# A change to a kernel

A Trainium2 kernel in raw Bass. Each change is traced through the code before it is run; then its result is given, and at the end why.

## The inputs

From the reference program:

~~~python
D_MODEL = 1024
BATCH = 1
SEQ = 256
DEPTH = 2
N_A = DEPTH // 2
N_B = DEPTH - N_A
D_FF = 2816
D_RNN = 1280
N_GATE_BLOCKS = 5
GATE_BW = D_RNN // N_GATE_BLOCKS
CONV_WIDTH = 4
LRU_C = 8.0
N_HEADS = 16
HEAD_DIM = D_MODEL // N_HEADS
DILATION_PAIRS = ((128, 1), (512, 4), (2048, 16))
N_GROUPS = len(DILATION_PAIRS)
DEEPNORM_ALPHA = float((2 * DEPTH) ** 0.25)
DEEPNORM_BETA = float((8 * DEPTH) ** -0.25)
LN_EPS = 1e-5
NEG_INF = -1e30
N_META = 16
CHUNK = 128
PAD = (-N_META) % CHUNK
RET_HEADS = 4
RET_DK = 48
RET_DV = 96
RET_QK = RET_HEADS * RET_DK
RET_W = RET_HEADS * RET_DV
POOL_WINDOWS = (2, 4, 8, 16)
POOL_GROUP = 64
POOL_W = len(POOL_WINDOWS) * POOL_GROUP
FOX_HEADS = 6
FOX_DH = 64
FOX_W = FOX_HEADS * FOX_DH
D_MIX = RET_W + POOL_W + FOX_W
IN_SPLITS = (RET_QK, RET_QK, RET_W, RET_W, POOL_W, FOX_W, FOX_W, FOX_W, FOX_HEADS)
D_IN = sum(IN_SPLITS)
D_FF_2 = -(-8 * D_MODEL // (3 * 256)) * 256
ROPE_BASE = 10000.0
NEG_INF_2 = -1e30
def setup_inputs(seed=0):
    out = dict(first_inputs(seed))
    for name, value in second_inputs(seed + 1).items():
        if name != "x":
            out[name + "_2"] = value
    return out
def setup_inputs(seed=0):
    import zlib
    import numpy as np
    out = dict(_drawn_inputs(seed))
    spreads = {}
    factors = {'rg_conv_b': 5.294,
     'rg_gate_b': 8.0,
     'ln_emb_g_2': 5.212,
     'ln_emb_b_2': 5.05,
     'ret_gn_g_2': 8.0,
     'ln1_g_2': 3.87,
     'ln1_b_2': 3.765,
     'ln2_g_2': 4.111,
     'ln2_b_2': 3.903}
    for name, (base, spread) in spreads.items():
        noise = np.random.default_rng([zlib.crc32(name.encode()), seed]).standard_normal(out[name].shape)
        drawn = base * np.exp(spread * noise) if base else spread * noise
        out[name] = __import__('jax').numpy.asarray(drawn.astype(out[name].dtype))
    for name, factor in factors.items():
        out[name] = (out[name] * factor).astype(out[name].dtype)
    return out
~~~

## The kernel

This version passes the check below. Parts that the changes do not touch are left out, as marked.

~~~python
import numpy as np
import concourse.bass as bass
from concourse import mybir
P = 128
D = 1024
KD = D // P
SEQ = 256
META = 16
TOK = SEQ + META
FF = 2816
KF = FF // P
HALF_F = KF // 2
# ... lines 13 to 31 left out
SLOTS = 4
AHEAD = 2
# ... lines 34 to 50 left out
N_PAR = C_BF + LAYERS_2
# ... lines 52 to 61 left out
class Stage:
    def __init__(self, name, chunks, tiles, units):
        self.name, self.chunks, self.tiles, self.units = name, chunks, tiles, units
        self.cols = tiles * P
        self.n0 = self.u0 = 0
def plan():
# ... lines 68 to 76 left out
    for st in s:
        st.n0, st.u0 = n, u
        n += st.chunks
        u += st.units
    for a, b in zip(s, s[1:]):
        a.next = b
    s[-1].next = None
    return s
def build(nc, x_in, meta_in, par_in, con_in, bias_in, con2_in, poolw_in, weights, out):
# ... lines 86 to 88 left out
    stages = plan()
    by_name = {st.name: st for st in stages}
# ... lines 91 to 114 left out
    con = place("con", [3 * P])
    ident, ones_d, ones_head = con[:, 0:P], con[:, P:2 * P], con[:, 2 * P:3 * P]
    par = place("par", [N_PAR])
    ab = place("ab", [N_LN * KD])
    eps = place("eps", [1])
# ... lines 120 to 124 left out
    spare = place("spare", [1])
# ... lines 126 to 167 left out
    w_a = place("w_a", [2, POOL_PAD + TOK])
    w_b = place("w_b", [2, POOL_PAD + TOK])
    std4 = place("std4", [TOK])
    cursor[0] = hhi_at + 10 * TOK * 4
    s_fox = place("s_fox", [2, FOX_SCORES])
    pT_fox = place("pT_fox", [2, KEYS_ALL])
    dg_fox = place("dg_fox", [2, 3, P])
    nmax_f = place("nmax_f", [2, 3])
    den_f = place("den_f", [2, 3])
    rden_f = place("rden_f", [2, 3])
    assert cursor[0] <= hlo_at
    cursor[0] = hlo_at + 10 * TOK * 4
    rot_in = place("rot_in", [4, TOK])
    rot = place("rot", [4, TOK])
    rtmp = place("rtmp", [2, TOK])
    sqh = place("sqh", [2, TOK])
    assert cursor[0] <= hlo_at + KF * TOK * 4
    psum = nc.psum_tensor("psum", [P, 8, 512], fp32)
    ps = psum.__enter__()
    sems = []
    def sem(name):
# ... lines 189 to 194 stand in the diff
    raw_landed = [sem(f"raw_landed{i}") for i in range(SLOTS)]
    w_hi_done = sem("w_hi_done")
    w_lo_done = sem("w_lo_done")
    chunk_used = sem("chunk_used")
    acc_free = sem("acc_free")
    x_hi_done = sem("x_hi_done")
    x_ready = sem("x_ready")
    ax_done = sem("ax_done")
    gate_done = sem("gate_done")
    h_hi_done = sem("h_hi_done")
    h_ready = sem("h_ready")
    mean_done = sem("mean_done")
    shift_done = sem("shift_done")
    shifted = sem("shifted")
    ax_shifted = sem("ax_shifted")
    xc_done = sem("xc_done")
    sums_done = sem("sums_done")
    stat_done = sem("stat_done")
    msq_done = sem("msq_done")
    sq_done = sem("sq_done")
    var_ready = sem("var_ready")
# ... lines 216 to 223 left out
    par_done = sem("par_done")
# ... lines 225 to 277 left out
    def steps(eng, count, body, start=0, done=0):
        full = (count - AHEAD) // SLOTS
        for s in range(SLOTS * done, SLOTS * start):
            body(s // SLOTS, s % SLOTS)
        if full - start > 1:
            with eng.Fori(start, full) as i:
                for j in range(SLOTS):
                    body(i, j)
        else:
            full = start
        for s in range(SLOTS * full, count):
            body(s // SLOTS, s % SLOTS)
    def at(st, i, j):
        return SLOTS * i + (st.n0 + j), (st.n0 + j) % SLOTS, i + (st.n0 + j) // SLOTS
    def ahead(st, i, j):
        cols = st.cols
        if isinstance(i, int) and SLOTS * i + j + AHEAD >= st.chunks:
            if st.next is None:
                return None
            cols = st.next.cols
        return *at(st, i, j + AHEAD), cols
    norms = [("out0", SEQ, "x"), ("rg_out", SEQ, "x"), ("out1", SEQ, "x"), ("out2", SEQ, "x"),
             ("o", SEQ, "x"), ("out3", SEQ, "y"), ("emb", TOK, "x"), ("mixo0", TOK, "x"),
             ("out4", TOK, "x"), ("mixo1", SEQ, "x"), ("out5", SEQ, "y")]
    norm_no = {name: n for n, (name, _, _) in enumerate(norms)}
    version, versions = {"start": 0}, 1
    for name, _, kind in norms:
        if kind == "x":
            version[name] = versions
            versions += 1
    tok0 = lambda T: TOK - T
    x_of = {}
    now = "start"
    for st in stages:
        x_of[st.name] = version[now]
        if st.name in norm_no:
            now = st.name if st.name in version else "emb"
    tokens = {st.name: SEQ if st.n0 < by_name["mix0"].n0 or st.n0 > by_name["mix1"].n0 else TOK for st in stages}
# ... lines 316 to 329 stand in the diff
                sp.wait_ge(w_lo_done, n - SLOTS + 1)
            sp.dma_start(raw[slot][:, 0:st.cols], weights[st.name][SLOTS * i + j]).then_inc(raw_landed[slot], 16)
        for st in stages:
            start = 0
# ... lines 334 to 339 stand in the diff
                sp.wait_ge(h_ready, KF + KR)
                sp.dma_start(dist[:, :], bias_in).then_inc(bias_landed, 16)
            if st.name == "out3":
                sp.wait_ge(at_ready, PAIRS)
                sp.dma_start(con2[:, :], con2_in).then_inc(con2_landed, 16)
                sp.dma_start(poolw[:, :, :, ], poolw_in).then_inc(con2_landed, 16)
            full = st.chunks // SLOTS
            if full - start > 1:
                with sp.Fori(start, full) as i:
                    for j in range(SLOTS):
                        load(st, i, j)
            else:
                full = start
            for s in range(SLOTS * full, st.chunks):
                load(st, s // SLOTS, s % SLOTS)
        for k in range(KD):
            sp.wait_ge(y_done, KD + k + 1)
            sp.dma_start(out[:, k, :], r[:, k, META:TOK]).then_inc(out_landed, 16)
        sp.wait_ge(out_landed, 16 * KD)
    @block.tensor
    def _(pe):
        def products(slot, tile, hi, lo, bank, T, start, stop):
            w = slice(tile * P, (tile + 1) * P)
# ... lines 363 to 375 left out
        def first_two(st):
            T = tokens[st.name]
            for j in range(2):
                pe.wait_ge(w_lo_done, st.n0 + j + 1)
            for k in range(KD):
                pe.wait_ge(x_ready, KD * x_of[st.name] + k + 1)
                for j in range(2):
                    last = products((st.n0 + j) % SLOTS, k, *x_tile(k, T), j, T, k == 0, k == KD - 1)
                    if k == KD - 1:
                        last.then_inc(chunk_used, 1)
        def all_from_x(st, behind):
            pe.wait_ge(acc_free, st.u0)
            first_two(st)
            for j in range(2, SLOTS):
                from_x(st, 0, j, j, behind(0, j))
            steps(pe, st.chunks, lambda i, j: from_x(st, i, j, j, behind(i, j)), start=1, done=1)
        def from_h(st, i, j, tiles, ready=None):
            T = tokens[st.name]
            t = slice(h_at(st), h_at(st) + T)
            n, slot, _ = at(st, i, j)
            pe.wait_ge(acc_free, SLOTS * i + (st.u0 + j - 3))
            pe.wait_ge(w_lo_done, n + 1)
            for k in range(tiles):
                if ready and j == 0 and isinstance(i, int) and i == 0:
                    ready(k)
                last = products(slot, k, h_hi[:, k, t], h_lo[:, k, t], j, T, k == 0, k == tiles - 1)
            last.then_inc(chunk_used, 1)
            shift(st, i, j)
# ... lines 404 to 409 stand in the diff
            st = by_name[f"in{f}"]
            all_from_x(st, lambda i, j: 2 * i + (st.u0 + j // 2 - 1))
            so = by_name[f"out{f}"]
            T = tokens[so.name]
            pe.wait_ge(acc_free, so.u0)
            def half(i, j):
                n, slot, _ = at(so, i, j)
                if j % 2 == 0:
                    pe.wait_ge(acc_free, 2 * i + (so.u0 + j // 2 - 1))
                pe.wait_ge(w_lo_done, n + 1)
                for t in range(HALF_F):
                    k = (j % 2) * HALF_F + t
                    if t == 0 or k >= KF - 2:
                        pe.wait_ge(h_ready, h_base[f] + (HALF_F if k == 0 else KF - 2 if t == 0 else k + 1))
                    last = products(slot, t, h_hi[:, k, 0:T], h_lo[:, k, 0:T], j // 2, T, k == 0, k == KF - 1)
                last.then_inc(chunk_used, 1)
                shift(so, i, j)
            steps(pe, so.chunks, half, start=1)
        def layer_norm(name):
            n = norm_no[name]
            T = norms[n][1]
            t = slice(tok0(T), TOK)
# ... lines 432 to 441 left out
            if name == "emb":
# ... lines 443 to 452 left out
            else:
# ... lines 454 to 457 left out
                pe.wait_ge(acc_free, by_name[name].u0 + by_name[name].units)
# ... lines 459 to 468 left out
        def recurrent():
            st = by_name["rg_u"]
            all_from_x(st, lambda i, j: SLOTS * i + (st.u0 + j - 3))
            sg = by_name["rg_gate"]
# ... lines 473 to 482 left out
            sy = by_name["rg_y"]
            pe.wait_ge(acc_free, sy.u0)
            steps(pe, sy.chunks, lambda i, j: from_x(sy, i, j, j, SLOTS * i + (sy.u0 + j - 3)))
            so = by_name["rg_out"]
            pe.wait_ge(acc_free, so.u0)
            steps(pe, so.chunks, lambda i, j: from_h(so, i, j, KR, ready=lambda k: pe.wait_ge(h_ready, KF + k + 1)))
        def keys_values():
            st = by_name["kv"]
# ... lines 491 to 497 left out
        def attention():
            st = by_name["q"]
# ... lines 500 to 506 left out
            def scores(a):
                hp, rows = a // 2, slice(HD * (a % 2), HD * (a % 2 + 1))
# ... lines 509 to 528 left out
            def values(a):
# ... lines 530 to 534 left out
                col = slice(HD * a, HD * (a + 1))
# ... lines 536 to 556 left out
            so = by_name["o"]
            steps(pe, so.chunks, lambda i, j: from_h(so, i, j, KD, ready=lambda k: pe.wait_ge(at_ready, k + 1)))
        def hybrid(l):
            st = by_name[f"mix{l}"]
# ... lines 561 to 568 left out
            def token_tiles(t):
                return slice(t * P, min((t + 1) * P, TOK))
            def fox_scores(h):
                rows = slice(HD * (h % 2), HD * (h % 2 + 1))
# ... lines 573 to 577 left out
                for q, (bank, c, n) in enumerate(((2, 0, P), (2, P, 2 * P), (3, 0, TOK))):
                    o = ps[0:P if q < 2 else META, bank, c:c + n]
                    nc.tensor.matmul(o, qf[rows, h // 2, token_tiles(q)], kf[rows, h // 2, 0:n], start=True, stop=False)
                    sel = con2[LOGIT_ROW:LOGIT_ROW + FOX_HEADS, B_SEL + h * P:B_SEL + h * P + (P if q < 2 else META)]
                    last = nc.tensor.matmul(o, sel, frow[LOGIT_ROW:LOGIT_ROW + FOX_HEADS, 1, 0:n], start=False, stop=True)
                last.then_inc(scored, 1)
            def fox_transposed(h):
# ... lines 585 to 587 left out
                for k in range(3):
                    for q in range(k, 3):
                        m = P if q < 2 else META
                        kn = P if k < 2 else META
# ... lines 592 to 595 left out
            def by_values(o, v, col, weights_t):
                for k in range(3):
                    kn = P if k < 2 else META
# ... lines 599 to 601 left out
            def fox_values(h):
# ... lines 603 to 607 left out
                by_values(o, vf_tok, slice(HD * h, HD * (h + 1)), pT_fox[:, h % 2, :]).then_inc(pv_done, 1)
            def transposes(src, tiles, dst_bank):
                for t in range(3):
                    for m in range(tiles):
                        last = nc.tensor.transpose(ps[0:P if t < 2 else META, dst_bank[t][0], dst_bank[t][1] + m * P:dst_bank[t][1] + (m + 1) * P],
# ... lines 613 to 634 left out
            def ret_scores(h):
                n = RET_HEADS * l + h
                rows = slice(32 * h, 32 * h + 32)
                if h >= 2:
                    pe.wait_ge(ret_d, n - 1)
                for k in range(3):
                    kn = P if k < 2 else META
                    o = ps[0:kn, 3 + h % 2, KEY_AT[k]:KEY_AT[k] + KEY_COLS[k]]
                    for half in range(2):
                        last = nc.tensor.matmul(o, rot[rows, 2 + half, token_tiles(k)], rot[rows, half, k * P:TOK],
                                                start=half == 0, stop=half == 1)
                last.then_inc(ret_s, 1)
            def ret_values(h):
# ... lines 648 to 651 left out
                by_values(acc(out_bank[h], 512), vr_tok, slice(P * h, P * (h + 1)), s_fox[:, h % 2, 0:KEYS_ALL]).then_inc(ret_o, 1)
# ... lines 653 to 659 left out
            pe.wait_ge(vt2_copied, 4 * l + 4)
            for m in range(2):
                last = nc.tensor.matmul(acc((2, 5)[m], TOK), poolw[:, l, m, :], w_b[:, m, POOL_PAD:], start=True, stop=True)
            last.then_inc(pool_mm, 1)
            for h in range(RET_HEADS):
                n = RET_HEADS * l + h
                pe.wait_ge(ret_osb, n + 1)
                nc.tensor.matmul(acc(out_bank[h], TOK), ones_head, osb[:, h, :], start=True, stop=True).then_inc(ret_mean, 1)
            for h in range(RET_HEADS):
                n = RET_HEADS * l + h
                pe.wait_ge(ret_sq, n + 1)
                last = nc.tensor.matmul(ps[0:RET_HEADS, 3, 0:TOK], con2[:, B_HEAD + RET_HEADS * h:B_HEAD + RET_HEADS * (h + 1)],
                                        sqh[:, h % 2, :], start=h == 0, stop=h == RET_HEADS - 1)
                last.then_inc(ret_var, 1)
            pe.wait_ge(ret_rstd, l + 1)
            for h in range(RET_HEADS):
                nc.tensor.matmul(acc(out_bank[h], TOK), con2[0:RET_HEADS, B_EXP + h * P:B_EXP + (h + 1) * P],
                                 std4[0:RET_HEADS, :], start=True, stop=True).then_inc(ret_bc, 1)
            so = by_name[f"mixo{l}"]
            def mixed(k):
                if k < RET_HEADS:
                    pe.wait_ge(ret_ready, RET_HEADS * l + k + 1)
# ... lines 682 to 688 stand in the diff
        layer_norm("rg_out")
        ffn(1)
        layer_norm("out1")
        keys_values()
        ffn(2)
        layer_norm("out2")
        attention()
        layer_norm("o")
        ffn(3)
        layer_norm("out3")
        layer_norm("emb")
        for l in range(LAYERS_2):
            hybrid(l)
            layer_norm(f"mixo{l}")
            ffn(4 + l)
            layer_norm(f"out{4 + l}")
    @block.scalar
    def _(act):
        own = [0]
        def link(ins):
            own[0] += 1
            ins.then_inc(act_step, 1)
            act.wait_ge(act_step, own[0])
        def round_chunk(n, slot, rnd, cols):
            act.wait_ge(raw_landed[slot], 16 * rnd + 16)
            if not isinstance(n, int) or n >= SLOTS:
# ... lines 715 to 734 stand in the diff
            def step(i, j):
                round_ahead(st, i, j)
                if j % 2 == 0:
                    p = 2 * i + j // 2
# ... lines 739 to 749 stand in the diff
            T = tokens[st.name]
            t = slice(tok0(T), TOK)
            if isinstance(i, int) and i + j == 0:
                return
            if isinstance(i, int) and i + j == 1:
                act.wait_ge(shifted, shifts_before(st) + 1)
                nc.scalar.activation(sq[:, 0, t], r[:, 0, t], ACT.Square).then_inc(sq_done, 1)
            act.wait_ge(acc_free, i + (st.u0 + j + 1))
            nc.scalar.activation(sq[:, i + j, t], r[:, i + j, t], ACT.Square).then_inc(sq_done, 1)
# ... lines 759 to 764 stand in the diff
            n = norm_no[name]
# ... lines 766 to 776 stand in the diff
                if kind == "x":
                    nc.scalar.activation(x_hi[:, k, t], r[:, k, t], ACT.Identity, bias=b(k)).then_inc(x_hi_done, 1)
                else:
                    nc.scalar.activation(r[:, k, t], r[:, k, t], ACT.Identity, bias=b(k)).then_inc(y_done, 1)
            if name == "out3":
                for k in range(KD):
                    act.wait_ge(shifted, n + 1 + k + 1)
                    nc.scalar.activation(sq[:, k, :], r[:, k, :], ACT.Square).then_inc(sq_done, 1)
            if kind == "x":
                for k in range(KD):
                    nc.scalar.activation(ax[:, k, t], r[:, k, t], ACT.Identity, scale=ALPHA,
                                         bias=ab[:, KD * n + k:KD * n + k + 1]).then_inc(ax_done, 1)
        def recurrent():
            st = by_name["rg_u"]
            col = lambda c, k: par[:, c + k:c + k + 1]
            for s in range(KR):
                round_ahead(st, s // SLOTS, s % SLOTS)
                act.wait_ge(chunk_used, st.n0 + s + 1)
                if s == 0:
                    act.wait_ge(pad_zero, 1)
                if s >= 2:
                    act.wait_ge(conv_done, s - 1)
# ... lines 799 to 802 left out
            sg = by_name["rg_gate"]
            act.wait_ge(spc_done, 1)
            for b in range(GATE_BLOCKS):
                round_ahead(sg, b // SLOTS, b % SLOTS)
                act.wait_ge(chunk_used, sg.n0 + b + 1)
# ... lines 808 to 819 left out
            sy = by_name["rg_y"]
            for s in range(KR):
# ... lines 822 to 824 left out
                act.wait_ge(chunk_used, sy.n0 + s + 1)
# ... lines 826 to 828 left out
            for half in range(2):
                c = slice(5 * half, 5 * half + 5)
                act.wait_ge(v_arg, 5 * half + 5)
                nc.scalar.activation(tnh[:, c, :], tnh[:, c, :], ACT.Sqrt).then_inc(v_root, 1)
            act.wait_ge(acc_free, sy.u0 + KR)
            for half in range(2):
                c = slice(5 * half, 5 * half + 5)
                nc.scalar.activation(ybr[:, c, :], ybr[:, c, :], ACT.Gelu_apprx_tanh).then_inc(gelu_done, 1)
            squares(by_name["rg_out"])
        def keys_values():
            st = by_name["kv"]
            for s in range(2 * KD):
                round_ahead(st, s // SLOTS, s % SLOTS)
                act.wait_ge(chunk_used, st.n0 + s + 1)
# ... lines 843 to 845 left out
            for t in range(2):
                for half in range(2):
                    nc.scalar.activation(v_tok[:, t, 512 * half:512 * half + 512], ps[:, 4 + 2 * t + half, :],
                                         ACT.Copy).then_inc(v_copied, 1)
        def attention():
            st = by_name["q"]
            def query(s):
                round_ahead(st, s // SLOTS, s % SLOTS)
                act.wait_ge(chunk_used, st.n0 + s + 1)
# ... lines 855 to 892 left out
            squares(by_name["o"])
        def hybrid(l):
            st = by_name[f"mix{l}"]
            f0 = FOX_HEADS * l
            lr = slice(LOGIT_ROW, LOGIT_ROW + FOX_HEADS)
            def tile(s):
                round_ahead(st, s // SLOTS, s % SLOTS)
                act.wait_ge(chunk_used, st.n0 + s + 1)
                src = acc(s % 2, TOK)
                if s == 0:
                    bf = par[lr, C_BF + l:C_BF + l + 1]
# ... lines 904 to 924 left out
            def exps(h):
                act.wait_ge(nmax_done, HEADS + f0 + h + 1)
                b = h % 2
                for q, (c, n) in enumerate(((0, P), (P, 2 * P), (3 * P, TOK))):
                    m = P if q < 2 else META
# ... lines 930 to 932 left out
            def copy_transposed(h):
# ... lines 934 to 938 left out
                nc.scalar.activation(pT_fox[0:META, h % 2, KEY_AT[2]:], ps[0:META, 4, KEY_AT[2]:KEYS_ALL], ACT.Copy).then_inc(pT_copied, 1)
# ... lines 940 to 942 left out
            def copy_values(n, dst, banks, cols):
                act.wait_ge(vt2_done, 2 * l + n + 1)
                for t in range(2):
                    ins = nc.scalar.activation(dst[:, t, 0:cols], ps[:, banks[t], 0:cols], ACT.Copy)
                    if t:
                        ins.then_inc(vt2_copied, 1)
                nc.scalar.activation(dst[0:META, 2, 0:cols], ps[0:META, banks[2], 0:cols], ACT.Copy).then_inc(vt2_copied, 1)
# ... lines 950 to 958 left out
                copy_transposed(h)
            tile(WIN_TILES - 1)
            round_output(2)
            copy_values(1, vr_tok, (6, 7, 2), RET_HEADS * P)
            act.wait_ge(acc_free, st.u0 + st.units)
            nc.scalar.activation(gsb[:, :, :], gsb[:, :, :], ACT.Silu).then_inc(silu2, 1)
            out_bank = (0, 1, 6, 7)
            for h in range(RET_HEADS):
                act.wait_ge(ret_o, RET_HEADS * l + h + 1)
                nc.scalar.activation(osb[:, h, :], acc(out_bank[h], TOK), ACT.Copy).then_inc(ret_osb, 1)
            act.wait_ge(pool_mm, l + 1)
            for m in range(2):
                nc.scalar.activation(h_hi[:, RET_HEADS + m, :], acc((2, 5)[m], TOK), ACT.Copy,
                                     scale=par[:, C_PS + 2 * l + m:C_PS + 2 * l + m + 1]).then_inc(pool_hi, 1)
            for h in range(RET_HEADS):
                n = RET_HEADS * l + h
                act.wait_ge(ret_xc, n + 1)
                if h >= 2:
                    act.wait_ge(ret_var, n - 1)
                nc.scalar.activation(sqh[:, h % 2, :], osb[:, h, :], ACT.Square).then_inc(ret_sq, 1)
            act.wait_ge(ret_var, RET_HEADS * (l + 1))
            nc.scalar.activation(std4[0:RET_HEADS, :], ps[0:RET_HEADS, 3, 0:TOK], ACT.Sqrt,
# ... lines 981 to 987 stand in the diff
        layer_norm("rg_out")
        ffn(1)
        layer_norm("out1")
        keys_values()
        ffn(2)
        layer_norm("out2")
        attention()
        layer_norm("o")
        ffn(3)
        layer_norm("out3")
        layer_norm("emb")
        for l in range(LAYERS_2):
            hybrid(l)
            layer_norm(f"mixo{l}")
            ffn(4 + l)
            layer_norm(f"out{4 + l}")
    @block.vector
    def _(dve):
        own = [0]
        def link(ins):
            own[0] += 1
            ins.then_inc(dve_step, 1)
            dve.wait_ge(dve_step, own[0])
        V = nc.vector
        f = lambda ap: ap.bitcast(fp32)
        def rest_of_chunk(n, slot, rnd, cols):
            dve.wait_ge(w_hi_done, n + 1)
# ... lines 1015 to 1020 stand in the diff
        def log1p(e, s, s2, p):
            link(V.tensor_scalar(s, e, 2.0, None, ALU.add))
            link(V.reciprocal(s, s))
            link(V.tensor_tensor(s, s, e, ALU.mult))
            link(V.tensor_tensor(s2, s, s, ALU.mult))
            link(V.tensor_scalar(p, s2, 1.0 / 17, None, ALU.mult))
            for odd in (15, 13, 11, 9, 7, 5, 3):
                link(V.scalar_tensor_tensor(p, p, 1.0 / odd, s2, ALU.add, ALU.mult))
# ... lines 1029 to 1040 stand in the diff
            link(V.scalar_tensor_tensor(s, p, 1.0, s, ALU.add, ALU.mult))
            link(V.tensor_scalar(s2, par[:, C_LAM:C_LAM + KR], -1.0, 0.0, ALU.mult, ALU.max))
            link(V.scalar_tensor_tensor(s, s, 2.0, s2, ALU.mult, ALU.add))
            link(V.tensor_scalar(nspc[:, :], s, -8.0, None, ALU.mult))
            V.tensor_scalar(spc[:, :], s, 8.0, None, ALU.mult).then_inc(spc_done, 1)
            dve.sem_inc(par_done, 1)
        def ffn(fn):
            st = by_name[f"in{fn}"]
            T = tokens[st.name]
            h0 = h_base[fn]
            def step(i, j):
                rest_ahead(st, i, j)
                if j % 2:
                    b = j // 2
                    p = 2 * i + b
                    dve.wait_ge(chunk_used, SLOTS * i + (st.n0 + j + 1))
                    dve.wait_ge(gate_done, 2 * i + (KF * fn + b + 1))
                    V.tensor_tensor(prod[:, b, 0:T], sgate[:, b, 0:T], acc(j, T), ALU.mult).then_inc(acc_free, 1)
                    dve.wait_ge(acc_free, 2 * i + (st.u0 + b + 1))
                    V.tensor_copy(h_hi[:, p, 0:T], prod[:, b, 0:T]).then_inc(h_hi_done, 1)
# ... lines 1061 to 1067 stand in the diff
                rest_ahead(so, i, j)
                if j % 2:
                    add_tile(so, 2 * i, j // 2, j // 2, SLOTS * i + (so.n0 + j + 1), 0.5 if fn < 4 else 1.0)
            steps(dve, so.chunks, out_step, start=1)
        def new_sums(st):
            dve.wait_ge(ax_done, KD * (x_of[st.name] + 1))
            link(V.memset(sums[:, :, :], 0.0))
        def add_tile(st, i, j, bank, chunks_used, scale):
            T = tokens[st.name]
            t = slice(tok0(T), TOK)
            m = i + j
            first = isinstance(i, int) and m == 0
            last = isinstance(i, int) and m == KD - 1
            def less_shift(tile, signal):
                return V.scalar_tensor_tensor(tile, acc(7, T), float(-KD), tile, ALU.mult, ALU.add).then_inc(signal, 1)
            def add_square(late):
                dve.wait_ge(sq_done, i + (KD * norm_no[st.name] + j - late + 1))
                return V.tensor_tensor(sums[:, 1, t], sums[:, 1, t], sq[:, i + (j - late), t], ALU.add)
            if isinstance(i, int) and m == 1:
                dve.wait_ge(shift_done, norm_no[st.name] + 1)
                less_shift(r[:, 0, t], shifted)
                dve.wait_ge(shifted, shifts_before(st) + 1)
                V.tensor_tensor(sums[:, 0, t], sums[:, 0, t], r[:, 0, t], ALU.add)
            if not first:
                less_shift(ax[:, m, t], ax_shifted)
                dve.wait_ge(ax_shifted, i + ((KD - 1) * n_sums[st.name] + j))
            if last:
                link(add_square(2))
# ... lines 1096 to 1101 stand in the diff
                dve.wait_ge(acc_free, i + (st.u0 + j + 1))
                V.tensor_tensor(sums[:, 0, t], sums[:, 0, t], r[:, m, t], ALU.add)
        def add_to_ax(st):
            new_sums(st)
            def step(i, j):
                rest_ahead(st, i, j)
                add_tile(st, SLOTS * i, j, j, SLOTS * i + (st.n0 + j + 1), 1.0)
            steps(dve, st.chunks, step)
        def layer_norm(name):
            n = norm_no[name]
            _, T, kind = norms[n]
            t = slice(tok0(T), TOK)
            nt = len(token_starts(T))
            def centre(k):
                if name == "emb":
                    dve.wait_ge(sq_done, KD * n + k + 2)
                mean = acc(4, T).unsqueeze(1).broadcast_to([P, 2, T])
                V.tensor_tensor(r[:, k:k + 2, t], r[:, k:k + 2, t], mean, ALU.subtract).then_inc(xc_done, 1)
            if name == "emb":
                dve.wait_ge(shift_done, n + 1)
                for k in range(KD):
                    dve.wait_ge(y_done, k + 1)
# ... lines 1124 to 1135 left out
            for k in range(KD + 1):
# ... lines 1137 to 1140 left out
                if k < KD:
                    V.scalar_tensor_tensor(r[:, k, t], r[:, k, t], par[:, C_G + KD * n + k:C_G + KD * n + k + 1],
                                           acc(6, T), ALU.mult, ALU.mult).then_inc(xn_done, 1)
                if k and kind == "x":
                    c = C_B + KD * n + k - 1
                    dve.wait_ge(x_hi_done, KD * v + k)
                    V.scalar_tensor_tensor(x_lo[:, k - 1, t], r[:, k - 1, t], par[:, c:c + 1], f(x_hi[:, k - 1, t]),
                                           ALU.add, ALU.subtract).then_inc(x_ready, 1)
        def recurrent():
            st = by_name["rg_u"]
            V.memset(upad[:, :, 0:CONV - 1], 0.0).then_inc(pad_zero, 1)
            for s in range(KR):
                rest_ahead(st, s // SLOTS, s % SLOTS)
                dve.wait_ge(u_raw, s + 1)
                dve.wait_ge(acc_free, st.u0 + s + 1)
                for j in range(CONV - 1):
                    ins = V.scalar_tensor_tensor(uc[:, s, :], upad[:, s % 2, j:j + SEQ],
                                                 par[:, C_CW + j * KR + s:C_CW + j * KR + s + 1], uc[:, s, :], ALU.mult, ALU.add)
# ... lines 1159 to 1166 left out
            sg = by_name["rg_gate"]
            for b in range(GATE_BLOCKS):
                rest_ahead(sg, b // SLOTS, b % SLOTS)
                dve.wait_ge(acc_free, sg.u0 + b + 1)
                c = slice(2 * b, 2 * b + 2)
                V.tensor_tensor(uc[:, c, :], uc[:, c, :], ybr[:, c, :], ALU.mult).then_inc(iu_done, 1)
            sy = by_name["rg_y"]
            for s in range(KR):
                rest_ahead(sy, s // SLOTS, s % SLOTS)
                dve.wait_ge(dec_done, s + 1)
                link(V.tensor_tensor(a2[:, s % 2, :], dec[:, s, :], dec[:, s, :], ALU.mult))
                V.scalar_tensor_tensor(tnh[:, s, :], a2[:, s % 2, :], 1.0, tnh[:, s, :], ALU.add, ALU.mult).then_inc(v_arg, 1)
            for half in range(2):
                c = slice(5 * half, 5 * half + 5)
                dve.wait_ge(v_root, half + 1)
                link(V.tensor_tensor(uc[:, c, :], uc[:, c, :], tnh[:, c, :], ALU.mult))
                for s in range(5 * half, 5 * half + 5):
                    V.tensor_tensor_scan(tnh[:, s, :], dec[:, s, :], uc[:, s, :], 0.0, ALU.mult, ALU.add).then_inc(dve_step, 1)
                    own[0] += 1
                dve.wait_ge(dve_step, own[0])
                dve.wait_ge(gelu_done, half + 1)
                link(V.tensor_tensor(dec[:, c, :], tnh[:, c, :], ybr[:, c, :], ALU.mult))
                for s in range(5 * half, 5 * half + 5):
                    V.tensor_copy(h_hi[:, s, 0:SEQ], dec[:, s, :]).then_inc(h_hi_done, 1)
                for s in range(5 * half, 5 * half + 5):
                    dve.wait_ge(h_hi_done, KF + s + 1)
                    V.tensor_tensor(h_lo[:, s, 0:SEQ], dec[:, s, :], f(h_hi[:, s, 0:SEQ]), ALU.subtract).then_inc(h_ready, 1)
            add_to_ax(by_name["rg_out"])
        def keys_values():
            st = by_name["kv"]
            steps(dve, st.chunks, lambda i, j: rest_ahead(st, i, j))
        def attention():
            st = by_name["q"]
            def rest(s):
                rest_ahead(st, s // SLOTS, s % SLOTS)
            def bias_max(a):
                slope = float(2.0 ** (-8.0 * (a + 1) / HEADS))
                b = a % 2
                dve.wait_ge(scored, a + 1)
                if a >= 2:
                    dve.wait_ge(pT_done, a - 1)
                for bank, c, n in ((2, 0, GROUPS * P), (3, GROUPS * P, 2 * SEQ), (4, GROUPS * P + 2 * SEQ, SEQ)):
                    ins = V.scalar_tensor_tensor(s_at[:, b, c:c + n], dist[:, c:c + n], slope, ps[:, bank, 0:n],
                                                 ALU.mult, ALU.add)
                ins.then_inc(biased, 1)
                dve.wait_ge(biased, a + 1)
                V.tensor_reduce(nmax[:, b, 0:1], s_at[:, b, 0:GROUPS * P], AX.X, ALU.max, negate=True)
                V.tensor_reduce(nmax[:, b, 1:2], s_at[:, b, GROUPS * P:], AX.X, ALU.max, negate=True).then_inc(nmax_done, 1)
            def diagonals(a):
                b = a % 2
                dve.wait_ge(probs, a + 1)
                link(V.reciprocal(rden[:, b, :], den[:, b, :]))
                for q in range(2):
                    ins = V.tensor_scalar(dg[:, b, q, :], ident, rden[:, b, q:q + 1], None, ALU.mult)
                ins.then_inc(dg_done, 1)
# ... lines 1222 to 1243 left out
            add_to_ax(by_name["o"])
        def hybrid(l):
            st = by_name[f"mix{l}"]
            f0 = FOX_HEADS * l
            lr = slice(LOGIT_ROW, LOGIT_ROW + FOX_HEADS)
            k2 = lambda c, n: con2[:, c:c + n]
            def rest(s):
                rest_ahead(st, s // SLOTS, s % SLOTS)
# ... lines 1252 to 1259 left out
            def mask_max(h):
# ... lines 1261 to 1266 left out
                V.tensor_tensor(s_fox[0:META, b, 3 * P:], ps[0:META, 3, 0:TOK],
                                con2[0:META, B_MASK + 3 * P:B_MASK + FOX_SCORES], ALU.add).then_inc(biased, 1)
# ... lines 1269 to 1271 left out
                V.tensor_reduce(nmax_f[0:META, b, 2:3], s_fox[0:META, b, 3 * P:], AX.X, ALU.max, negate=True).then_inc(nmax_done, 1)
            def diagonals(h):
# ... lines 1274 to 1276 left out
                link(V.reciprocal(rden_f[0:META, b, 2:3], den_f[0:META, b, 2:3]))
                for q in range(3):
                    m = P if q < 2 else META
                    ins = V.tensor_scalar(dg_fox[0:m, b, q, 0:m], con[0:m, 0:m], rden_f[0:m, b, q:q + 1], None, ALU.mult)
# ... lines 1281 to 1285 left out
            def rotate(which):
# ... lines 1287 to 1289 left out
                for half, (p, q, op) in enumerate(((cos, sin, ALU.subtract), (sin, cos, ALU.add))):
                    V.tensor_tensor(rtmp[:, 0, :], x1, p, ALU.mult)
                    link(V.tensor_tensor(rtmp[:, 1, :], x2, q, ALU.mult))
                    ins = V.tensor_tensor(rot[:, 2 * which + half, :], rtmp[:, 0, :], rtmp[:, 1, :], op)
                    ins.then_inc(rot_done, 1)
                    dve.wait_ge(rot_done, 4 * l + 2 * which + half + 1)
            def pool():
# ... lines 1297 to 1299 left out
                both = slice(0, 2)
# ... lines 1301 to 1304 left out
                tok = slice(POOL_PAD, end)
                half = P // 2
                for m in range(2):
                    V.tensor_copy(w_b[0:half, m, tok], w_a[0:half, m, tok]).then_inc(dve_step, 1)
# ... lines 1309 to 1329 left out
            def decay(h):
# ... lines 1331 to 1336 left out
                V.tensor_tensor(s_fox[0:META, h % 2, KEY_AT[2]:KEYS_ALL], ps[0:META, 3 + h % 2, KEY_AT[2]:KEYS_ALL],
                                con2[0:META, c + KEY_AT[2]:c + KEYS_ALL], ALU.mult).then_inc(ret_d, 1)
# ... lines 1339 to 1345 left out
            for m in range(2):
                dve.wait_ge(pool_hi, 2 * l + m + 1)
                V.scalar_tensor_tensor(h_lo[:, RET_HEADS + m, :], acc((2, 5)[m], TOK),
                                       par[:, C_PS + 2 * l + m:C_PS + 2 * l + m + 1], f(h_hi[:, RET_HEADS + m, :]),
# ... lines 1350 to 1353 left out
            for h in range(RET_HEADS):
# ... lines 1355 to 1357 left out
                link(V.scalar_tensor_tensor(osb[:, h, :], osb[:, h, :], par[:, c:c + 1], acc(out_bank[h], TOK), ALU.mult, ALU.mult))
# ... lines 1359 to 1362 left out
            add_to_ax(by_name[f"mixo{l}"])
# ... lines 1364 to 1376 left out
        layer_norm("out3")
        layer_norm("emb")
# ... lines 1379 to 1388 left out
def constants():
    con = np.zeros((P, 3, P), np.float32)
    con[:, 0] = np.eye(P)
    con[:, 1] = 1.0 / D
    con[:RET_DV, 2] = 1.0 / RET_DV
# ... lines 1394 to 1425 left out
    c2[:META, B_MASK + 5 * P:B_MASK + 5 * P + META] = below[:META, :META]
    for n, w in enumerate(POOL_WINDOWS):
        rows = slice(64 * (n % 2), 64 * (n % 2) + 64)
        c2[rows, B_CNT + (n // 2) * TOK:B_CNT + (n // 2 + 1) * TOK] = 1.0 / np.minimum(np.arange(TOK) + 1, w)
    return con.reshape(P, 3 * P), bias, c2
def chunks(w, halves=1):
# ... lines 1432 to 1459 left out
def kernel(**inputs):
# ... lines 1461 to 1468 left out
    for f in range(6):
        weights[f"in{f}"] = chunks(ffn_in[f])
        weights[f"out{f}"] = chunks(ffn_out[f], 2)
    y_cols, u_cols = np.split(a["rg_w_in"][0], 2, axis=1)
    weights["rg_u"], weights["rg_y"] = chunks(u_cols), chunks(y_cols)
    gate = a["rg_gate_w"][0].reshape(2, GATE_BLOCKS, 2, P, 2, P)
    weights["rg_gate"] = np.ascontiguousarray(gate.transpose(1, 3, 0, 4, 2, 5).reshape(GATE_BLOCKS, P, 8 * P))
    weights["rg_out"] = chunks(a["rg_w_out"][0])
    weights["kv"] = chunks(a["kv_w"])
    q = a["attn_w_q"][0].reshape(D, GROUPS, PAIRS, P).transpose(0, 2, 1, 3)
    weights["q"] = chunks(q.reshape(D, GROUPS * PAIRS * P))
    weights["o"] = chunks(a["attn_w_o"][0])
    for l in range(LAYERS_2):
        weights[f"mix{l}"] = chunks(hybrid_columns(a["w_in_2"][l]))
        weights[f"mixo{l}"] = chunks(hybrid_rows(a["w_out_2"][l]))
# ... lines 1484 to 1488 left out
    par = np.zeros((P, N_PAR), f32)
    par[:, C_G:C_B] = tiles(np.concatenate(gains))
    par[:, C_B:C_CW] = tiles(np.concatenate(shifts))
    par[:, C_CW:C_CB] = tiles(a["rg_conv_w"][0].reshape(-1))
    par[:, C_CB:C_GB] = tiles(a["rg_conv_b"][0])
    par[:, C_GB:C_LAM] = tiles(a["rg_gate_b"][0].reshape(-1))
    par[:, C_LAM:C_GN] = tiles(a["rg_lam"][0])
    par[:RET_DV, C_GN:C_PS] = a["ret_gn_g_2"].reshape(-1, RET_DV).T
    par[:, C_PS:C_BF] = tiles(a["pool_scale_2"].reshape(-1))
    par[LOGIT_ROW:LOGIT_ROW + FOX_HEADS, C_BF:] = a["b_f_2"].T
    poolw = np.zeros((P, LAYERS_2, 2, P), f32)
    for l in range(LAYERS_2):
        for n in range(len(POOL_WINDOWS)):
            s = slice(64 * (n % 2), 64 * (n % 2) + 64)
            poolw[s, l, n // 2, s] = a["pool_w_2"][l, n]
    con, bias, con2 = constants()
    feature_major = lambda v: np.ascontiguousarray(v.reshape(-1, KD, P).transpose(2, 1, 0))
    arrays = {"x": feature_major(a["x"][0]), "meta": feature_major(a["meta_2"]), "par": par, "con": con,
# ... lines 1507 to 1511 left out
    build(nc, d["x"], d["meta"], d["par"], d["con"], d["bias"], d["con2"], d["poolw"],
# ... lines 1513 to 1515 left out
~~~

## The check

Each version is built for the chip and then run in the instruction-level simulator with its race detector on. The run must end, and the outputs must be finite and agree with the reference within bounds. A version can fail by a data race, a semaphore race, a deadlock, NaN or inf, wrong values, a read of memory that it has not written, or a refusal by the build. The simulator fills memory that was never written with NaN and refuses most reads of bytes that still belong to an earlier tile.

## Change 1, to the kernel above

~~~diff
--- before.py
+++ after.py
@@ -189,6 +189,7 @@
         s = nc.semaphore(name)
         sems.append(s)
         return s.__enter__()
+    x_landed = [sem(f"x_landed{i}") for i in range(2)]
     inputs_in = sem("inputs_in")
     bias_landed = sem("bias_landed")
     con2_landed = sem("con2_landed")
@@ -316,14 +317,12 @@
     h_at = lambda st: META if st.name == "mixo1" else 0
     token_starts = lambda T: [tok0(T) + min(t * P, T - P) for t in range(-(-T // P))]
     n_sums = {name: n for n, name in enumerate(x[0] for x in norms if x[0] != "emb")}
+    behind_norm = {a.next.name for a in stages if a.name in norm_no and a.next}
     shifts_before = lambda st: norm_no[st.name] + (KD - 1 if norm_no[st.name] > norm_no["emb"] else 0)
     acc = lambda bank, T: ps[:, bank, 0:T]
     h_base = [0, KF + KR, 2 * KF + KR, 3 * KF + KR, 4 * KF + KR, 5 * KF + KR]
     @block.sync
     def _(sp):
-        sp.dma_start(r[:, :, META:TOK], x_in).then_inc(inputs_in, 16)
-        sp.dma_start(par[:, :], par_in).then_inc(inputs_in, 16)
-        sp.dma_start(con[:, :], con_in).then_inc(inputs_in, 16)
         def load(st, i, j, first=False):
             n, slot, _ = at(st, i, j)
             if not first:
@@ -334,6 +333,11 @@
             if st.n0 == 0:
                 for j in range(SLOTS):
                     load(st, 0, j, first=True)
+                    if j < 2:
+                        half = slice(KD // 2 * j, KD // 2 * (j + 1))
+                        sp.dma_start(r[:, half, META:TOK], x_in[:, half, :]).then_inc(x_landed[j], 16)
+                sp.dma_start(par[:, :], par_in).then_inc(inputs_in, 16)
+                sp.dma_start(con[:, :], con_in).then_inc(inputs_in, 16)
                 sp.dma_start(r[:, :, 0:META], meta_in).then_inc(inputs_in, 16)
                 start = 1
             if st.name == "in1":
@@ -404,6 +408,7 @@
         def shift(st, i, j):
             if isinstance(i, int) and i == 0 and j == (2 if st.chunks == 2 * KD else 1):
                 T = tokens[st.name]
+                pe.wait_ge(inputs_in, 48)
                 pe.wait_ge(acc_free, st.u0 + 1)
                 nc.tensor.matmul(acc(7, T), ones_d, r[:, 0, tok0(T):TOK], start=True, stop=True).then_inc(shift_done, 1)
         def ffn(f):
@@ -682,7 +687,6 @@
                 elif k == RET_HEADS:
                     pe.wait_ge(pool_ready, 2 * l + 2)
             steps(pe, so.chunks, lambda i, j: from_h(so, i, j, MIX_K, ready=mixed))
-        pe.wait_ge(inputs_in, 64)
         ffn(0)
         layer_norm("out0")
         recurrent()
@@ -715,20 +719,30 @@
                 act.wait_ge(chunk_used, n - SLOTS + 1)
             nc.scalar.activation(whi[slot][:, 0:cols], raw[slot][:, 0:cols], ACT.Copy).then_inc(w_hi_done, 1)
         def round_ahead(st, i, j):
+            if st.name in behind_norm and isinstance(i, int) and i == 0 and j < 2:
+                return
             a = ahead(st, i, j)
             if a:
                 round_chunk(*a)
+        def before_norm(st):
+            nc.scalar.activation(spare[:, :], eps[:, :], ACT.Sqrt)
+            if st.next:
+                round_chunk(*ahead(st.next, 0, 0))
         def start():
-            act.wait_ge(inputs_in, 64)
-            for n in range(AHEAD):
-                round_chunk(n, n, 0, stages[0].cols)
+            round_chunk(0, 0, 0, stages[0].cols)
             for k in range(KD):
+                act.wait_ge(x_landed[k // (KD // 2)], 16)
                 nc.scalar.activation(x_hi[:, k, META:TOK], r[:, k, META:TOK], ACT.Copy).then_inc(x_hi_done, 1)
+                if k == 1:
+                    round_chunk(1, 1, 0, stages[0].cols)
+        def parameters():
             for k in range(KD):
                 nc.scalar.activation(ax[:, k, META:TOK], r[:, k, META:TOK], ACT.Copy, scale=ALPHA).then_inc(ax_done, 1)
+            act.wait_ge(inputs_in, 48)
             nc.scalar.activation(ab[:, :], par[:, C_B:C_B + N_LN * KD], ACT.Copy, scale=ALPHA).then_inc(par_done, 1)
             link(nc.scalar.activation(lser[:, 0, :], par[:, C_LAM:C_LAM + KR], ACT.Abs))
             nc.scalar.activation(lser[:, 1, :], lser[:, 0, :], ACT.Exp, scale=-1.0).then_inc(ser_e, 1)
+            act.wait_ge(par_done, 2)
         def ffn(f):
             st = by_name[f"in{f}"]
             T = tokens[st.name]
@@ -739,11 +753,15 @@
                     act.wait_ge(chunk_used, SLOTS * i + (st.n0 + j + 1))
                     act.wait_ge(acc_free, 2 * i + (st.u0 + j // 2 - 1))
                     nc.scalar.activation(sgate[:, j // 2, 0:T], acc(j, T), ACT.Silu).then_inc(gate_done, 1)
-            steps(act, st.chunks, step, start=int(st.n0 == 0))
+            steps(act, st.chunks, step, start=1)
+            if f == 0:
+                parameters()
             so = by_name[f"out{f}"]
             def out_step(i, j):
                 round_ahead(so, i, j)
                 if j % 2:
+                    if isinstance(i, int) and SLOTS * i + j == so.chunks - 1:
+                        before_norm(so)
                     square(so, 2 * i, j // 2)
             steps(act, so.chunks, out_step, start=1)
         def square(st, i, j):
@@ -759,6 +777,8 @@
         def squares(st):
             def step(i, j):
                 round_ahead(st, i, j)
+                if SLOTS * i + j == st.chunks - 1:
+                    before_norm(st)
                 square(st, SLOTS * i, j)
             steps(act, st.chunks, step)
         def layer_norm(name):
@@ -766,11 +786,13 @@
             _, T, kind = norms[n]
             t = slice(tok0(T), TOK)
             nt = len(token_starts(T))
-            nc.scalar.activation(spare[:, :], eps[:, :], ACT.Sqrt)
             act.wait_ge(stat_done, n + 1)
             nc.scalar.activation(msq[:, 0:nt], ps[:, 5, 0:nt], ACT.Square).then_inc(msq_done, 1)
             act.wait_ge(var_ready, n + 1)
             nc.scalar.activation(std_t[:, 0:nt], var_t[:, 0:nt], ACT.Sqrt, bias=eps[:, 0:1]).then_inc(std_done, 1)
+            nxt = None if name == "out3" else by_name["out3" if name == "emb" else name].next
+            if nxt:
+                round_chunk(*ahead(nxt, 0, 1))
             b = lambda k: par[:, C_B + KD * n + k:C_B + KD * n + k + 1]
             for k in range(KD):
                 act.wait_ge(xn_done, KD * n + k + 1)
@@ -981,7 +1003,6 @@
                                  bias=eps[0:RET_HEADS, 0:1]).then_inc(ret_std, 1)
             squares(by_name[f"mixo{l}"])
         start()
-        act.wait_ge(par_done, 2)
         ffn(0)
         layer_norm("out0")
         recurrent()
@@ -1015,6 +1036,8 @@
             V.tensor_tensor(wlo[slot][:, 0:cols], raw[slot][:, 0:cols], f(whi[slot][:, 0:cols]),
                             ALU.subtract).then_inc(w_lo_done, 1)
         def rest_ahead(st, i, j):
+            if st.name in behind_norm and isinstance(i, int) and i + j == 0:
+                return
             a = ahead(st, i, j)
             if a:
                 rest_of_chunk(*a)
@@ -1029,12 +1052,14 @@
         def start():
             link(V.memset(eps[:, :], LN_EPS))
             dve.sem_inc(acc_free, SLOTS)
-            for n in range(AHEAD):
-                rest_of_chunk(n, n, 0, stages[0].cols)
+            rest_of_chunk(0, 0, 0, stages[0].cols)
             for k in range(KD):
                 dve.wait_ge(x_hi_done, k + 1)
                 V.tensor_tensor(x_lo[:, k, META:TOK], r[:, k, META:TOK], f(x_hi[:, k, META:TOK]),
                                 ALU.subtract).then_inc(x_ready, 1)
+                if k == 1:
+                    rest_of_chunk(1, 1, 0, stages[0].cols)
+        def parameters():
             dve.wait_ge(ser_e, 1)
             s, s2, p = lser[:, 2, :], lser[:, 3, :], lser[:, 4, :]
             log1p(lser[:, 1, :], s, s2, p)
@@ -1061,7 +1086,9 @@
                     dve.wait_ge(h_hi_done, 2 * i + (h0 + b + 1))
                     V.tensor_tensor(h_lo[:, p, 0:T], prod[:, b, 0:T], f(h_hi[:, p, 0:T]),
                                     ALU.subtract).then_inc(h_ready, 1)
-            steps(dve, st.chunks, step)
+            steps(dve, st.chunks, step, start=1)
+            if fn == 0:
+                parameters()
             so = by_name[f"out{fn}"]
             new_sums(so)
             def out_step(i, j):
@@ -1096,6 +1123,8 @@
                 add_square(1).then_inc(sums_done, 1)
             elif not first and not (isinstance(i, int) and m == 1):
                 add_square(2)
+            if last and st.next:
+                rest_of_chunk(*ahead(st.next, 0, 0))
             dve.wait_ge(chunk_used, chunks_used)
             V.scalar_tensor_tensor(r[:, m, t], acc(bank, T), scale, ax[:, m, t], ALU.mult, ALU.add).then_inc(acc_free, 1)
             if not first and not last:
~~~

### Trace

1. Hunks in order.
- New `x_landed[0..1]` semaphores.
- `behind_norm` is a set of stage names. The start DMAs for `r`, `par` and `con` leave the top of the SP block.
- SP issues `r` as two halves after loads 0 and 1. `par`, `con` and meta follow on `inputs_in` (3 x 16 = 48).
- PE `shift` waits `inputs_in` 48; the wait for 64 before `ffn(0)` goes.
- ACT `round_ahead` skips steps 0 and 1 of a `behind_norm` stage. `before_norm` runs the `spare` Sqrt and rounds next-stage chunk 2. `start` is interleaved, and `parameters` is split off with the `par_done` wait.
- ACT ffn in-stage gets `start=1`, `parameters()` runs for f == 0, and `before_norm` is called at the last out step.
- `squares` calls `before_norm`. `layer_norm` drops its Sqrt and rounds chunk 3. The old `par_done` wait goes.
- DVE `rest_ahead` skips step 0 only. `start` is interleaved and `parameters` split off. The in-stage gets `start=1`. `add_tile` handles next chunk 2 at its last tile.

2. Start. ACT rounds chunk 0, waits `x_landed[0]` 16, makes `x_hi` 0 and 1, rounds chunk 1, and waits `x_landed[1]` at k = 4. DVE mirrors it: chunk 0, `x_lo` 0 and 1, chunk 1. PE `first_two` waits `w_lo_done` 1 and 2, then `x_ready`. SP loads 0 to 3 wait for nothing. There is no cycle. Each `x_landed` semaphore has one DMA, so 16 means that half has landed.

3. The removed waits for 64 covered `con`, `par` and `r`. The first printed PE use of `ones_d` is `shift` of out0, behind `pe.wait_ge(inputs_in, 48)`. ACT reads `par` after its own wait for 48. DVE reads `par` in `log1p`, after `ser_e`, which ACT raises after that wait. All three DMAs sum to exactly 48, so no partial count from two of them can pass. Whether `lser` shares bytes with the buffers of ffn 0 is decided in lines left out.

4. Is ffn 0 deadlocked by `parameters`? ACT reaches it after its in-stage and raises `ser_e`. DVE runs `log1p`, then `spc_done` and `par_done`, and ACT's `par_done` wait of 2 is met. `new_sums` waits `ax_done` 8, raised earlier by ACT. It runs through.

5. Chunk 2 ahead of the norm, with out0 -> rg_u, N = rg_u.n0. out0 has 16 chunks, so full = 3, Fori(1, 3), and steps 12 to 15 are static. At step 15 ACT rounds N+1, then `before_norm` rounds N+2, waiting `chunk_used` >= N-1, which is out0's chunk 14. PE's chunk 14 needs `acc_free` u0+6, so tiles 0 to 5. DVE's tile 5 needs squares 0 to 3, already issued. DVE at tile 7 does `add_square(1)` (square 6, issued at ACT's previous step), then `rest_of_chunk(N+2)`. `wlo[slot]` is free because `w_hi_done` N+3 follows ACT's `chunk_used` wait. Nothing here waits in a ring.

6. Chunk 3. ACT's `layer_norm` rounds N+3, needing `chunk_used` >= N, all of out0. DVE does N+3 at step 1 of the next stage, since its skip covers only `i + j == 0`. For out3 the norm gives `None` and emb uses `by_name["out3"].next`, so mix0's chunk 3 is rounded once. out5 has no next stage.

7. The skip needs an integer i: `isinstance(i, int) and i + j == 0`. Is every DVE stage in `behind_norm` static at its first trip? The in-stages now use `start=1`, so their first four steps are Python integers. rg_u is `for s in range(KR)`. q and mix pass `s // SLOTS`, though their calls are among omitted lines.

8. kv remains. By the order `layer_norm("out1")`, `keys_values()` it follows out1, so it is in `behind_norm`. Its DVE line is unchanged: `steps(dve, st.chunks, lambda i, j: rest_ahead(st, i, j))`. ACT's loop over `range(2 * KD)` gives 16 chunks. Then full = (16 - 2) // 4 = 3 and start = 0, so `full - start > 1` and `eng.Fori(0, 3)` is emitted with a runtime i. `isinstance(i, int)` is False, so the body for j = 0 holds `rest_of_chunk` and is run on trip 0 too.

9. Follow it, with N = kv.n0. During out1's last tile DVE made chunk N+2, and `w_lo_done` became N+3. On trip 0, j = 0, DVE does chunk N+2 again. Its only wait is `w_hi_done` >= N+3, long met. It rewrites `wlo[(N+2)%4]` and raises `w_lo_done` to N+4, although chunk N+3 is not made.

10. What touches those bytes meanwhile? SP's load of N+6 targets `raw[(N+2)%4]` and waits `w_lo_done` >= N+6-4+1 = N+3. The first pass satisfied that before the norm; loads N+4 and N+5 need only N+1 and N+2. So SP can write this raw slot while or before DVE reads it the second time. DVE waits for no `raw_landed`, and ACT's observation covered round N+2 only. The DMA write and DVE read are unordered. If the DMA has landed, the result is raw of N+6 minus whi of N+2.

11. The second `wlo` write is unordered against PE too: `w_lo_done` N+3 was reached already, so PE may read chunk N+2's low part while DVE rewrites it. With the count one high ever after, PE can start N+3 at N+4 before its low part exists. SP's raw reload also runs one chunk early, for the rest of the run. ACT's kv rounding is static and skips correctly, so it does not match DVE's extra trip.

12. Does it hang instead? An extra increment only loosens waits, and later `w_hi_done` waits still count properly. `w_lo_done` has a single incrementing engine in order, so this is not different increments racing. Corrupted low parts could give wrong values, but the race detector meets the unordered raw access in kv first.

13. Ranking: the duplicated `rest_of_chunk` in kv is fixed by the emitted loop and occurs on every schedule. Nothing printed before kv fails. The forecast is a data race on `raw`/`wlo` at the start of kv.

Verdict before the run: it fails with a data race (chance of passing: 4 in 100).

### Result

The version failed with a data race.

~~~text
RaceCondition: Single-core race (core 0)
READ(raw3_52) without proper synchronization with prior op WRITE(raw3_52) that updates raw_landed3 to 640, but this READ only waited on raw_landed3 >= 624. The prior op is SDMA packets on HWDGE queue of SP (qSPDynamicHW) engines 0,1,2,3,4,5,6,7,8,9,10,11,12,13,14,15 (#165 on engine 0).
Prior Instruction I-517 :  SP DMACopy out=[dt.float32@raw3_52_set:[[1408, 128], [1, 1024]], R64[SP_bcreg0_lo:SP_bcreg0_hi]] in=[dt.float32@w_kv_set:R[SP_tmp_515][[1024, 128], [1, 1024]], R64[SP_bcreg0_lo:SP_bcreg0_hi]] queue=qSPDynamicHW mode=Copy oob_is_err=True cce_op=AluOpType.bypass single_packet=False ant_dge_precooked=True  update:S[raw_landed3]+=16
Current Instruction I-14528 : DVE TensorTensor wait:S[w_hi_done]>=R[DVE_tmp_14525] out=[dt.float32r@wlo3_60_set:[[1408, 128], [1, 1024]]] in=[dt.float32@raw3_52_set:[[1408, 128], [1, 1024]], dt.float32@whi3_56_set:[[1408, 128], [1, 1024]]] op=AluOpType.subtract  update:S[w_lo_done]++1
~~~

## Trying a fix

Steps 8 to 10 found it: the read of `raw3_52`, covered to 624, is the repeat of kv's chunk N+2; the write reaching 640 loads N+6. The repair must make kv's first DVE trip static, as `start=1` already does for the in-stages; no other printed caller needs it.

~~~diff
--- before.py
+++ after.py
@@ -1224,5 +1224,5 @@
         def keys_values():
             st = by_name["kv"]
-            steps(dve, st.chunks, lambda i, j: rest_ahead(st, i, j))
+            steps(dve, st.chunks, lambda i, j: rest_ahead(st, i, j), start=1)
         def attention():
             st = by_name["q"]
~~~

Steps 0 to 3 of kv become Python integers, so step 0 is skipped and step 1 makes chunk N+3. `Fori(1, 3)` and two static steps follow, and `w_lo_done` again rises once per chunk, in step with `w_hi_done`. No space or semaphore is added. The remaining risk is a fault after kv that this race hid, above all around emb and mix0, where chunks 2 and 3 are split over two norms; their printed counts agree. Chance of passing: 90 in 100.

The patched version passed the check.

The run confirms the cause and that no later fault was hidden on the checked run; the patched version was not run on a chip. The patch cures the fault: chunk N+2 is made once. It adds no wait and gives up nothing of the change; no other printed place needs mending. The forecast's "two static steps" is wrong: with `full` 3 and 16 chunks, four follow the loop, 12 to 15.

## Why change 1 failed

The rule comes from the code: `rest_ahead` skips a step only under `isinstance(i, int) and i + j == 0`, so the skip holds only where that step is emitted with a Python integer. Before the change kv's first steps could stay in the register loop, because nothing was skipped and chunk N+2 was made once, there.

A chip would be exposed too (not run). The engines are independent and ordered only by semaphores, so DVE could subtract `whi` of chunk N+2 from raw data of N+6.

The trace in hindsight. The trace's forecast was right. Step 8 decided it and steps 9 and 10 hold. Two details are wrong without changing the verdict. In step 3, `log1p` does not read `par`: `parameters` reads it after the call to `log1p`, which is still after `ser_e`. In step 5, square 6 is issued at ACT's step 13; step 14 only rounds a chunk. Counting stages gives N = 153, so the chunks are 155 and 159. Steps 3 and 7 left doubts on omitted lines (the bytes of `lser`, the q and mix calls). The patched version differs from the failing one only by `start=1` and passes, which settles them for the simulator. The `wlo` overlap with PE and the early start of N+3 in step 11 come from the same duplicate, which the patched version no longer makes; the message names neither.

To carry over. When a change moves a loop's first steps elsewhere and skips them by a test such as `isinstance(i, int)`, check for every stage on every engine that those steps are emitted with Python integers, not inside a register loop.
